# A change to a kernel

A Trainium2 kernel in Tile. Each change is traced through the code before it is run; then its result is given, and at the end why.

## The inputs

From the reference program:

~~~python
D_MODEL = 1024
BATCH = 1
SEQ = 2048
DEPTH = 1
DEC_BATCH = 8
DEC_SEQ = 4
PAST_LEN = 4096
PAGE_SIZE = 128
D_MIX = D_MODEL
N_HEADS_ATT = 8
HEAD_DIM = 64
D_ATT = N_HEADS_ATT * HEAD_DIM
N_GROUPS_SGU = 8
SGU_GROUP_DIM = 64
D_SGU = N_GROUPS_SGU * SGU_GROUP_DIM
CHUNK = 128
BRANCHES = ((128, 1), (512, 4), (2048, 16))
WINDOW = max(w for w, _ in BRANCHES)
Q_BLOCK = 128
N_BUCKETS = 32
MAX_DISTANCE = WINDOW
D_FF = -(-8 * D_MODEL // (3 * 256)) * 256
D_IN = 3 * D_ATT + 2 * D_SGU
EPS = 1e-6
NEG_INF = -1e30
kernel_name = "hymba_dilated_sgu_decoder_step"
_drawn_inputs = setup_inputs
def setup_inputs(seed: int = 0) -> dict:
    key = jax.random.key(seed)
    ks = jax.random.split(key, 20)
    wb = min(WINDOW, PAST_LEN)
    f32 = jnp.float32
    nrm = lambda k, shape: jax.random.normal(k, shape, dtype=f32)
    return {
        "x_prompt": nrm(ks[0], (BATCH, SEQ, D_MODEL)),
        "x_sample": nrm(ks[1], (DEC_BATCH, DEC_SEQ, D_MODEL)),
        "cache_k_win": nrm(ks[2], (DEPTH, DEC_BATCH, wb, N_HEADS_ATT, HEAD_DIM)),
        "cache_v_win": nrm(ks[3], (DEPTH, DEC_BATCH, wb, N_HEADS_ATT, HEAD_DIM)),
        "norm1_g": 1.0 + 0.02 * nrm(ks[4], (DEPTH, D_MODEL)),
        "w_in": nrm(ks[5], (DEPTH, D_MODEL, D_IN)) * D_MODEL ** -0.5,
        "sgu_ln_g": 1.0 + 0.02 * nrm(ks[6], (DEPTH, D_SGU)),
        "sgu_ln_b": 0.02 * nrm(ks[7], (DEPTH, D_SGU)),
        "sgu_w": nrm(ks[8], (DEPTH, N_GROUPS_SGU, CHUNK, CHUNK)) * CHUNK ** -0.5,
        "sgu_b": 1.0 + 0.02 * nrm(ks[9], (DEPTH, N_GROUPS_SGU, CHUNK)),
        "w_out": nrm(ks[10], (DEPTH, D_MIX, D_MODEL)) * D_MIX ** -0.5,
        "norm2_g": 1.0 + 0.02 * nrm(ks[11], (DEPTH, D_MODEL)),
        "w_gate": nrm(ks[12], (DEPTH, D_MODEL, D_FF)) * D_MODEL ** -0.5,
        "w_up": nrm(ks[13], (DEPTH, D_MODEL, D_FF)) * D_MODEL ** -0.5,
        "w_down": nrm(ks[14], (DEPTH, D_FF, D_MODEL)) * D_FF ** -0.5,
        "rel_bias": 0.5 * nrm(ks[15], (N_BUCKETS, N_HEADS_ATT)),
        "final_g": 1.0 + 0.02 * nrm(ks[16], (D_MODEL,)),
    }
def setup_inputs(seed=0):
    import zlib
    import numpy as np
    out = dict(_drawn_inputs(seed))
    spreads = {}
    factors = {'norm1_g': 2.871,
     'sgu_ln_g': 2.743,
     'sgu_ln_b': 2.849,
     'sgu_b': 4.716,
     'norm2_g': 4.571,
     'final_g': 2.854}
    for name, (base, spread) in spreads.items():
        noise = np.random.default_rng([zlib.crc32(name.encode()), seed]).standard_normal(out[name].shape)
        drawn = base * np.exp(spread * noise) if base else spread * noise
        out[name] = jnp.asarray(drawn.astype(out[name].dtype))
    for name, factor in factors.items():
        out[name] = (out[name] * factor).astype(out[name].dtype)
    return out
~~~

## The kernel

This version passes the check below. Parts that the changes do not touch are left out, as marked.

~~~python
import math
from contextlib import ExitStack
import numpy as np
import concourse.bass as bass
import concourse.tile as tile
from concourse import mybir
from concourse._compat import with_exitstack
from concourse.masks import make_identity
F32 = mybir.dt.float32
F32R = mybir.dt.float32r
AF = mybir.ActivationFunctionType
OP = mybir.AluOpType
# ... lines 13 to 16 left out
P = 128
T = 2048
NT = T // P
D = 1024
KD = D // P
H = 8
C = 64
# ... lines 24 to 29 stand in the diff
WB = 2048
EPS = 1e-6
BIG = 3.0e38
SL = 352
RUN = P // NT
def dap(t, offset, pattern):
    return bass.AP(tensor=t.tensor, offset=t.offset + offset, ap=pattern)
class Plan:
    PHASES = ("early", "exp", "low", "scores", "turn", "mid", "values", "out", "misc", "store")
    def __init__(self):
        self.events = []
        self.n = 0
    def at(self, step, phase, fn, *args):
        self.events.append((step, self.PHASES.index(phase), self.n, fn, args))
        self.n += 1
    def run(self, end):
        now = sorted((v for v in self.events if v[0] < end), key=lambda v: v[:3])
        self.events = [v for v in self.events if v[0] >= end]
        for v in now:
            v[3](*v[4])
@with_exitstack
def hymba_step(ctx: ExitStack, tc: tile.TileContext, A: dict, O: dict):
    nc = tc.nc
    sync, act, dve, pool, pe = nc.sync, nc.scalar, nc.vector, nc.gpsimd, nc.tensor
# ... lines 54 to 60 stand in the diff
    pool_ = {}
    ring = [0, 1]
    def ps_s():
        return psum_s.tile([P, 2, 512], F32, name="ps_s", tag="s", bufs=2)
    def bank(which):
        return psum.tile([P, 512], F32, name="ps_%s%d" % ("ttoo"[which], which), tag="b%d" % which, bufs=1)
    def ps_m(which=None):
        if which is None:
            turn[3] = which = (turn[3] + 1) % 4
        return pool_["pm"].tile([P, 512], F32, name="ps_m%d" % which, tag="m%d" % which, bufs=1)
    def ps_o():
        turn[1] ^= 1
        return bank(2 + turn[1])
# ... lines 74 to 83 left out
    cat_d = dram.tile([D + DA, T], F32, name="cat_d")
    f_d = dram.tile([H, 2, T], F32, name="f_d")
    l12_d = dram.tile([H, 768], F32, name="l12_d")
    l3_d = dram.tile([H, 256], F32, name="l3_d")
    b_d = dram.tile([H, P, 768], F32, name="b_d")
# ... lines 89 to 98 stand in the diff
        return consts.tile([P, width], F32, name=tag, tag=tag, bufs=bufs)[:rows]
    def split_sb(hi, lo, src, eng_hi=None, eng_lo=None):
        if eng_hi is None:
            act.activation(hi, src, AF.Copy)
# ... lines 103 to 105 left out
    def newton(r, v):
        dve.reciprocal(r, r)
        if r.shape[-1] == 1:
            dve.tensor_scalar(v, v, r, r, op0=OP.mult, op1=OP.mult)
            dve.tensor_scalar(v, v, -0.5, 1.5, op0=OP.mult, op1=OP.add)
            dve.tensor_scalar(r, r, v, None, op0=OP.mult)
            return
        dve.tensor_mul(v, v, r)
        dve.tensor_mul(v, v, r)
        dve.tensor_scalar(v, v, -0.5, 1.5, op0=OP.mult, op1=OP.add)
        dve.tensor_mul(r, r, v)
# ... lines 117 to 122 left out
    at = plan.at
    ctx.enter_context(tc.manual_schedule(engines={ET.PE, ET.DVE, ET.Activation, ET.Pool, ET.SP}))
    rp = right.enter_context(tc.tile_pool(name="rp", bufs=1, side="right"))
    def zn_tile():
        return rp.tile([P, 512], F32, name="zn", tag="zn", bufs=3)
    def pair_tile(dtype=F32R):
        return rp.tile([P, 2, 512], dtype, name="pair", tag="pair", bufs=2)
    def wide_tile(name):
        return rp.tile([P, 4, 512], F32R, name=name, tag="wide", bufs=2)
    def raw_tile():
        return rp.tile([P, 512], F32, name="raw", tag="raw", bufs=RAW)
    RAW = 3
    xp = left.enter_context(tc.tile_pool(name="xp", bufs=8))
    wp = left.enter_context(tc.tile_pool(name="wp", bufs=8))
# ... lines 137 to 152 left out
    ORDER = ("qkugv", "ugqkv")
    COL = {"q": 0, "k": DA, "v": 2 * DA, "u": 3 * DA, "g": 4 * DA}
    W = {}
    def w_load(n):
        half, ki, k = n // (5 * KD), n // KD % 5, n % KD
        c0 = COL[ORDER[half][ki]]
# ... lines 159 to 162 left out
        wh = wp.tile([P, 512], F32R, name="wh", tag="wh")
# ... lines 164 to 166 left out
        r, k, wh = W.pop((n, "r")), n % KD, W[n][0]
        wl = wp.tile([P, 512], F32R, name="wl", tag="wl")
# ... lines 169 to 174 left out
    xn = {}
# ... lines 176 to 179 left out
        xn[t] = xn["two"][:, z:z + 2]
# ... lines 181 to 183 left out
        act.activation(x, x, AF.Square, accum_out=ss[:, t:t + 1])
# ... lines 185 to 219 left out
        mask["xn"] = quad_tile()[0:2 * SR, 0:2]
# ... lines 221 to 240 left out
        wh, wl = W[(half * 5 + ki) * KD + k]
# ... lines 242 to 255 left out
        act.activation(z, ps, AF.Copy, scale=(rstdn if key == "q" else rstd)[:, t:t + 1])
# ... lines 257 to 294 left out
        act.activation(src, src, AF.Copy, scale=r)
# ... lines 296 to 454 left out
        pp, nm, _ = unit["p", bg]
# ... lines 456 to 458 left out
        pp, _, _ = unit.pop(("p", bg))
# ... lines 460 to 466 left out
        bi = b % 4
# ... lines 468 to 475 left out
        bi = b % 4
        unit["z1"] = z1 = sp.tile([P, 2, ST * H], F32R, name="z1", tag="z1", bufs=1)
        src = pT[:, 2, bi].rearrange("p t h -> p (t h)")
# ... lines 479 to 504 left out
    def sample_out_c(b):
        unit["ao"] = ao = zn_tile()[0:ST]
# ... lines 507 to 513 stand in the diff
            xT[t] = (xp.tile([P, KD, P], F32R, name="xh", tag="xh"), xp.tile([P, KD, P], F32R, name="xl", tag="xl"))
        sync.dma_start(r, A["x_promptT"][z * 512:(z + 1) * 512, t * P:(t + 1) * P].rearrange("(k p) t -> p k t", p=P))
    def x_half_split(t, z):
        ks = slice(z * 4, z * 4 + 4)
# ... lines 518 to 521 left out
    first = [("w", 0), ("x", 0, 0), ("w", 1), ("w", 2), ("w", 3), ("x", 1, 0), ("x", 2, 0), ("w", 4), ("x", 0, 1), ("w", 5), ("x", 1, 1),
# ... lines 523 to 539 left out
    for t, s0, s1 in ((4, -1, 1), (5, -1, 2), (6, 3, 7), (7, 4, 9)):
# ... lines 541 to 670 left out
    ro = right.enter_context(tc.tile_pool(name="ro", bufs=1, side="right", reuse_waits="tile"))
    hev_stack = ExitStack()
    hev = hev_stack.enter_context(tc.tile_pool(name="hev", bufs=1, side="right", reuse_waits="tile"))
    def hsmall(tag, width, bufs, rows=P):
        return ro.tile([P, width], F32, name=tag, tag=tag, bufs=bufs)[:rows]
    def row_tile(name):
        return ro.tile([P, D], F32, name=name, tag="row", bufs=2)
# ... lines 678 to 685 left out
        for nm, w_, parts in (("qh", 0, (0, 0)), ("k", 1, (0, 1)), ("ql", 0, (1, 1))):
# ... lines 687 to 695 left out
            t_ = d["vb"] = value_tile(2 * h + 1)
# ... lines 697 to 699 left out
        t_ = d["vp"] = value_tile(2 * h)
# ... lines 701 to 705 left out
            t_ = d["vb"] = value_tile(2 * h + 1)
# ... lines 707 to 722 left out
        k0 = max(0, n - 4)
# ... lines 724 to 727 left out
        c0 = 512 - n1 * P
# ... lines 729 to 737 left out
        d, st, n, s, c0, w = (it[x] for x in ("d", "st", "n", "s", "c0", "w"))
# ... lines 739 to 751 left out
        hh = grp["ph"][:, slots, :]
# ... lines 753 to 768 left out
        for lo, p, hi in it["lo"]:
# ... lines 770 to 788 left out
        dst = obs[h][:, G * 512:(G + 1) * 512]
# ... lines 790 to 834 left out
        def __init__(self, h, st, eng):
            self.h, self.st, self.eng = h, st["t"], eng
# ... lines 837 to 840 left out
        def b(self):
            self.p = pt = ps_a()
            for z in range(2):
                pe.matmul(pt[:, z * NT:(z + 1) * NT], self.m[:, z].rearrange("p r m -> p (r m)"), sel_n, start=True, stop=True)
# ... lines 845 to 847 left out
        def __init__(self, stats, n0=0, n1=NT):
            self.h, self.t, self.n0, self.n, self.eng = stats.h, stats.st[:, :, n0:n1], n0, n1 - n0, stats.eng
# ... lines 850 to 874 left out
        def turn(self, place=None):
            self.p = pt = (place or ps_a)()
            pe.transpose(pt[0:2 * self.n, 0:P], self.w.rearrange("p a t -> p (a t)"), ident)
        def store(self, place=None):
            n = 2 * self.n
            rows = place()[0:n, 0:P] if place else ap_.tile([2 * NT, P], F32, name="fr", tag="fr", bufs=2)[0:n]
# ... lines 881 to 890 left out
        for z, t_ in enumerate(mf[h, ch]):
            sync.dma_start(t_, dap(f_d, (h * 2 + z) * T + ch * 512, [[0, P], [1, 512]]))
    def merge(h, ch, eng, part=None):
# ... lines 894 to 935 left out
    def load(h):
        next(loads[h])
# ... lines 938 to 978 left out
        for (y, ph), fn in zip(steps, "abc"):
            at(y, ph, lambda fn=fn: getattr(d["s"], fn)())
        return d
    def weights_of(d, steps, n0=0, n1=NT):
        w = {}
        at(*steps[0], lambda: w.update(w=Weights(d["s"], n0, n1)))
        for (y, ph), fn in zip(steps, "weights_a weights_b weights_c weights_d weights_e turn store".split()):
# ... lines 986 to 1049 left out
    lo = low.enter_context(tc.tile_pool(name="lo", bufs=1, reuse_waits="tile"))
    hod = left.enter_context(tc.tile_pool(name="hod", bufs=1, reuse_waits="tile"))
    hv = left.enter_context(tc.tile_pool(name="hv", bufs=1, reuse_waits="tile"))
    ap_ = left.enter_context(tc.tile_pool(name="attn", bufs=2, reuse_waits="tile"))
# ... lines 1054 to 1057 left out
    FC = 2
    TOK = (0, 4, 1, 3, 5, 2, 6)
    def fraw():
        return pool_["fw"].tile([P, 512], F32, name="fr", tag="fr", bufs=8)
    def op_tile():
        t_ = pool_["fg"].tile([P, 2, 512], F32R, name="op", tag="op", bufs=8)
        return t_[:, 0], t_[:, 1]
    def wide_pair(name):
        t_ = rp.tile([P, 2, 1024], F32R, name=name, tag="wide", bufs=2)
        return t_[:, 0], t_[:, 1]
    def ob_pair(name):
        t_ = lo.tile([P, 2, 1024], F32R, name=name, tag="ob", bufs=2)
        return t_[:, 0], t_[:, 1]
    def square_tile():
        return pair_tile(F32).rearrange("p a b -> p (a b)")
    pieces = [(src, dst, b, q) for src, dst in (("cache_k", "ks"), ("cache_v", "vs")) for b in range(SB) for q in range(8)]
    def roll(n):
        for src, dst, b, q in pieces[:n]:
            r0, r1 = q * 256, min((q + 1) * 256, WB - ST)
            sync.dma_start(O[dst][b, r0:r1, :], A[src][b, ST + r0:ST + r1, :])
        del pieces[:n]
    clock = [0]
    due, seq = {}, []
    def later(n, fn, *args, ahead=False):
        due[clock[0] + n, not ahead, len(seq)] = (fn, args)
        seq.append(0)
    def tick():
        clock[0] += 1
        while due and min(due)[0] <= clock[0]:
            fn, args = due.pop(min(due))
            fn(*args)
    class Block:
        def __init__(self, b0, b1):
            self.b0, self.nt = b0, b1 - b0
            self.last = b1 == NT
            self.rows = [P] * self.nt + ([SR] if self.last else [])
            self.w = 64 + (SR // 2 // self.nt if self.last else 0)
            self.acc, self.wo, self.cat, self.late, self.h, self.open, self.s1 = {}, {}, {}, {}, {}, {}, {}
            self.half1, self.xn = {}, {}
        def place(self):
            self.X = []
            for nm in ("xh2", "xl2"):
                t_ = fc.tile([P, 6 * 28 * 64], F32R, name=nm, tag=nm)
                self.X.append(t_[:, 0:self.nt * 28 * self.w].rearrange("p (i n) -> p i n", i=self.nt))
# ... lines 1102 to 1108 stand in the diff
        if B.rows[i] == P:
            t0 = (B.b0 + i) * P
            sync.dma_start(x, A["x_prompt"][t0:t0 + P, :])
# ... lines 1112 to 1119 left out
    def split_wo(B, half, s, place, eng_lo=None):
        B.wo[half, s] = wh, wl = place(s)
# ... lines 1122 to 1129 left out
    def load_cat(B, i, a, b, place=None):
        t0 = (B.b0 + i) * P
# ... lines 1132 to 1135 left out
        for dst, r0, n in ((cl[:, a:b], a * P, b - a), (ch[:, m:b], D + (m - 4) * P, b - m)):
            sync.dma_start(dst.bitcast(F32), cat_d[r0:r0 + n * P, t0:t0 + P].rearrange("(s p) t -> p s t", p=P))
        B.late[i] = (ch, cl)
    def split_cat(B, i, a=0, b=KD, staged=raw_tile):
# ... lines 1140 to 1145 left out
        for y0, y1, src in ((a, min(m, b), cl[:, a:min(m, b)].bitcast(F32)), (m, b, x)):
# ... lines 1147 to 1171 left out
    def rms_b(s1, n, more=None):
        if more is not None:
            dve.tensor_scalar(s1[:n, 0:1], s1[:n, 0:1], more[:n], None, op0=OP.add)
        dve.tensor_scalar(s1[:n, 1:2], s1[:n, 0:1], 1.0 / D, EPS, op0=OP.mult, op1=OP.add)
        act.activation(s1[:n, 2:3], s1[:n, 1:2], AF.Sqrt)
    def rms_c(s1, n):
        v, r = s1[:n, 1:2], s1[:n, 2:3]
        newton(r, v)
        return r
    def norm2_half(B, i, junk=None):
        B.s1[i] = s1 = fl.tile([P, 4], F32, name="s1", tag="s1", bufs=6)
        act.activation(zn_tile() if junk is None else junk, B.acc[i][:, 0:512], AF.Square, accum_out=s1[:, 0:1])
    def norm2_square(B, i, junk):
        n = B.rows[i]
        s1 = B.s1.get(i)
        if s1 is not None:
            act.activation(B.X[0][:, i, 0:512] if junk is None else junk, B.acc[i][:, 512:1024], AF.Square, accum_out=s1[:, 3:4])
# ... lines 1189 to 1202 stand in the diff
            xn = B.xn.pop(i)
            pts = self.pts = []
            for kk in range(2):
                pt = ps_t()
                for k in range(4):
                    c0 = (kk * 4 + k) * P
                    pe.transpose(pt[:, k * P:k * P + n], xn[:n, c0:c0 + P], ident[:n, :n])
                pts.append(pt.rearrange("p (k t) -> p k t", k=4)[:, :, 0:n].rearrange("p k (z t) -> p z k t", z=2))
# ... lines 1211 to 1217 stand in the diff
        def first(self):
            hi, lo_ = self.to
            (b11, b12), (b21, b22) = ((p_[:, 0], p_[:, 1]) for p_ in self.pts)
            (t1, t2), (t3, t4) = ((s_[:, 0], s_[:, 1]) for s_ in self.sums)
            act.activation(t4, b12, AF.Copy)
# ... lines 1223 to 1239 left out
        for z, eng in enumerate((act, dve)):
# ... lines 1241 to 1246 left out
    def norm2_slot(B, k, order):
# ... lines 1248 to 1259 left out
        if cur is not None:
            s1, more = norm2_square(B, cur, zn_tile() if k == n and B.last else None)
        if x:
            x.second()
        if cur is not None:
            rms_b(s1, B.rows[cur], more)
            r = rms_c(s1, B.rows[cur])
        if x:
            x.third()
        if cur is not None:
            norm2_scale(B, cur, r)
# ... lines 1271 to 1304 stand in the diff
            eng.tensor_sub(d[1], d[3], d[0])
        else:
            d[5] = d[1]
            eng.tensor_sub(d[5], d[2], d[1])
    def keep(f, j):
        sync.dma_start(ab_d[f, j], ab[f][j])
# ... lines 1311 to 1347 stand in the diff
    wd = {}
    def split_down(f, eng_lo=None):
        wd[f % FC] = ob_pair("dw")
        split_sb(*wd[f % FC], raws.pop(("d", f)), eng_lo=eng_lo)
    def product(B, u, q):
# ... lines 1353 to 1357 left out
        wh, wl = ops[f, q]
# ... lines 1359 to 1385 left out
        elif q == 4:
            dve.tensor_add(c21, c21, ps)
            dve.tensor_add(c22, c21, u["s1"])
        elif q == 5:
            dve.tensor_add(c12, c12, ps)
# ... lines 1391 to 1397 stand in the diff
            for args in lows:
                if f + 1 < NF:
# ... lines 1400 to 1421 stand in the diff
        cs = slice(half * 512, (half + 1) * 512)
        for z in range(FC):
            dh, dl = wd[z]
            hh, hl, hs_ = h[z]
            if B.rows[i] == P:
                ts = slice(i * P, (i + 1) * P)
                pairs = ((hh[:, ts], dh), (hh[:, ts], dl), (hl[:, ts], dh))
            else:
                pairs = ((hs_, dh), (hs_, dl))
            for y, (l_, r_) in enumerate(pairs):
                pe.matmul(ps[0:nr], l_, r_[:, cs], start=(z == 0 and y == 0),
                          stop=(z == FC - 1 and y == len(pairs) - 1))
        dve.tensor_add(B.acc[i][0:nr, cs], B.acc[i][0:nr, cs], ps[0:nr])
    def down_unit(B, i, h):
        tick()
        for half in range(2):
            down_half(B, i, h, half, ps_o())
    def first_downs(B, i0, i1, h):
        halves = [(i, half, ps) for i in (i0, i1) for half, ps in ((0, ps_o()), (1, ps_m()))]
        for z in range(FC):
            dh, dl = wd[z]
            hh, hl, _ = h[z]
            for y, (i, half, ps) in enumerate(halves):
                if y % 2 == 0 and z:
                    tick()
                cs = slice(half * 512, (half + 1) * 512)
                ts = slice(i * P, (i + 1) * P)
                for x, (l_, r_) in enumerate(((hh[:, ts], dh), (hh[:, ts], dl), (hl[:, ts], dh))):
# ... lines 1450 to 1521 stand in the diff
    gain = []
    U0 = L + 7
    def last_head_free():
        hev_stack.close()
        pool_["fg"] = right.enter_context(tc.tile_pool(name="fg", bufs=8, side="right", reuse_waits="tile"))
# ... lines 1527 to 1554 left out
    plan.run(L + 2)
    pairs.close()
# ... lines 1557 to 1570 stand in the diff
    def half1_split(B, eng_lo, *ss):
        for s in ss:
# ... lines 1573 to 1576 left out
    def sources(B, f, *js):
        for j in js:
            if B.b0 == 0:
                load_quarter(f, j)
            else:
                load_source(f, j)
# ... lines 1583 to 1592 stand in the diff
            open_part(B, i, range(c * 4, c * 4 + 4), c == 0, c == 1)
    def second_phase(B, order, after=None):
        for k, i in enumerate(order):
            norm2_slot(B, k, order)
            B.half1[i] = ps = ps_o()
# ... lines 1598 to 1604 left out
        later(1, norm2_slot, B, len(order), order, ahead=True)
        last = {}
# ... lines 1607 to 1613 left out
    def first_block(B):
# ... lines 1615 to 1627 left out
        def factors():
            for ch in (2, 3):
                merge_load(h, ch)
            half1_load(*range(KD))
        def rest():
# ... lines 1633 to 1639 stand in the diff
        def root_ahead():
            t_ = fl.tile([P, 4], F32, name="s1", tag="s1", bufs=6)
            act.activation(t_[:, 0:1], ident[:, 0:1], AF.Sqrt)
        w = last_half["w"]
        for n, what in ((1, [(w.turn, lambda: ps_t(1)), (w.store, zn_tile)]), (2, [(split_cat, B, 3), (factors,)]),
# ... lines 1645 to 1665 left out
        B.banks = {i: y for y, i in enumerate(order)}
        B.place()
        tiles = [i for i in order if B.rows[i] == P]
# ... lines 1669 to 1679 left out
        for y, fn in enumerate(finals):
# ... lines 1681 to 1686 left out
        for fn in downs:
# ... lines 1688 to 1692 left out
    for bi, B in enumerate(blocks):
# ... lines 1694 to 1698 left out
            hs4 = consts.tile([P, 4, 2 * SR], F32R, name="hs4", tag="cats")
        nb = None if B.last else blocks[bi + 1]
        part = 4 if B.nt == 6 else 2
        units = [dict(f=0, a=0, b=part), dict(f=0, a=part, b=B.nt)] + [dict(f=f, a=0, b=B.nt) for f in range(1, NF)]
        rows = list(range(len(B.rows)))
        last_h = {}
        def one(u, q):
# ... lines 1706 to 1714 left out
            if f + 1 < NF:
                prepare(B, f + 1, q)
            if f + 2 < NF:
# ... lines 1718 to 1758 stand in the diff
    s = a.shape
# ... lines 1760 to 1765 stand in the diff
    large = me + (np.log(df / np.float32(me)) / np.float32(math.log(2048 / me)) * np.float32(16)).astype(np.int32)
    return np.where(dist < me, dist, np.minimum(large, 31))
def _count(d, branches):
    n = np.zeros(d.shape, np.int64)
# ... lines 1770 to 1805 left out
def _arrays(inp):
    f = {k: np.asarray(v) for k, v in inp.items()}
    x = _by_residue(f["x_prompt"].reshape(T, D), 0)
    a = {
# ... lines 1810 to 1815 left out
        "norm1_c": f["norm1_g"].reshape(KD, P).T,
        "w_in": f["w_in"][0],
        "sgu_ln_g": f["sgu_ln_g"],
        "sgu_ln_b": f["sgu_ln_b"],
        "sgu_wT": _by_residue(_by_residue(f["sgu_w"][0].transpose(2, 0, 1), 0), 2),
# ... lines 1821 to 1829 stand in the diff
    }
    a.update(_shape_constants())
    return {k: np.ascontiguousarray(v) for k, v in a.items()}
def kernel(**inputs):
# ... lines 1834 to 1836 left out
    arrays, A, O = {}, {}, {}
    for name, a in _arrays(inputs).items():
        arrays[f"in_{name}_dram"] = a
        A[name] = nc.dram_tensor(f"in_{name}_dram", a.shape, mybir.dt.from_np(a.dtype), kind="ExternalInput").ap()
    for name, shape in _OUT.items():
        O[name] = nc.dram_tensor(f"out_{name}_dram", shape, F32, kind="ExternalOutput").ap()
# ... lines 1843 to 1850 left out
~~~

## The check

Each version is built for the chip and then run in the instruction-level simulator with its race detector on. The run must end, and the outputs must be finite and agree with the reference within bounds. A version can fail by a data race, a semaphore race, a deadlock, NaN or inf, wrong values, a read of memory that it has not written, or a refusal by the build. The simulator fills memory that was never written with NaN and refuses most reads of bytes that still belong to an earlier tile. Tile gives a tile its slot at its first write; tiles of one tag take their slots in the order in which the code first writes them, while other ready work may be reordered; a deadlock over slots is found when the kernel is built.

## Change 1, to the kernel above

~~~diff
--- before.py
+++ after.py
@@ -24,6 +24,7 @@
 DA = 512
 FF = 2816
 NF = FF // P
+NJ = 10
 SB = 8
 ST = 4
 SR = SB * ST
@@ -54,7 +55,7 @@
     consts = ctx.enter_context(tc.tile_pool(name="consts", bufs=1))
     psum = ctx.enter_context(tc.tile_pool(name="psum", bufs=2, space=PSUM))
     dram = ctx.enter_context(tc.tile_pool(name="dram", bufs=1, space=DRAM))
-    left, low, right = ExitStack(), ExitStack(), ExitStack()
+    left, low, right, stay = ExitStack(), ExitStack(), ExitStack(), ExitStack()
     pairs = ExitStack()
     psum_s = pairs.enter_context(tc.tile_pool(name="psum_s", bufs=2, space=PSUM))
     turn = [0, 0, 0, 0]
@@ -89,10 +90,13 @@
     cs_d = dram.tile([SR, D], F32, name="cs_d")
     zs_d = dram.tile([3, SR, DA], F32, name="zs_d")
     ab_d = dram.tile([NF, 7, P, 512], F32, name="ab_d")
+    h_d = dram.tile([2 * NJ, 2, P, T // 2], F32, name="h_d")
+    t_d = dram.tile([NJ, 4, P, 512], F32, name="t_d")
+    x1_d = dram.tile([T, D], F32, name="x1_d")
+    xs1_d = dram.tile([SR, D], F32, name="xs1_d")
     ident = consts.tile([P, P], F32, name="ident")
     make_identity(nc, ident)
     g1c = consts.tile([P, KD], F32, name="g1c")
-    g2c = consts.tile([P, KD], F32, name="g2c")
     rstd = consts.tile([P, NT], F32, name="rstd")
     rstdn = consts.tile([P, NT], F32, name="rstdn")
     def small(tag, width, bufs, rows=P):
@@ -507,7 +511,6 @@
         act.activation(ao, unit["pa"][0:ST, :], AF.Copy)
         sync.dma_start(cs_d[b * ST:(b + 1) * ST, 0:DA], unit["ao"])
     sync.dma_start(g1c, A["norm1_c"])
-    sync.dma_start(g2c, A["norm2_c"])
     def x_half(t, z):
         xT[t, z] = r = sp.tile([P, DA], F32, name="kv", tag="kv", bufs=6).rearrange("p (k t) -> p k t", k=4)
         if z == 0:
@@ -1102,7 +1105,7 @@
             self.ops = [x.rearrange("p i (j k w) -> p i j k w", j=7, k=4) for x in self.X]
     def acc_tile(B, i):
         if i not in B.acc:
-            B.acc[i] = fc.tile([P, D], F32, name="acc%d" % i, tag="acc%d" % i)[0:P if B.rows[i] == P else 2 * SR]
+            B.acc[i] = fa.tile([P, D], F32, name="acc%d" % i, tag="acc%d" % i)[0:P if B.rows[i] == P else 2 * SR]
         return B.acc[i]
     def load_acc(B, i):
         x = acc_tile(B, i)
@@ -1189,14 +1192,14 @@
             return s1, s1[:, 3:4]
         s1 = fl.tile([P, 4], F32, name="s1", tag="s1", bufs=6)
         if n != P:
-            B.xn[i] = fc.tile([P, D], F32, name="xns", tag="acc5")
+            B.xn[i] = fa.tile([P, D], F32, name="xns", tag="acc5")
         act.activation(B.X[0][:, i, 0:D] if n == P else B.xn[i][:n], B.acc[i][:n], AF.Square, accum_out=s1[:n, 0:1])
         return s1, None
     def norm2_scale(B, i, r):
         n = B.rows[i]
         if n == P:
             B.xn[i] = square_tile()
-        act.activation(B.xn[i][:n], B.acc[i][:n], AF.Copy, scale=r)
+        dve.scalar_tensor_tensor(B.xn[i][:n], B.acc[i][:n], r, gain[0][:n], op0=OP.mult, op1=OP.mult)
     class Operands:
         def __init__(self, B, i):
             n = self.n = B.rows[i]
@@ -1211,7 +1214,7 @@
             if n == P:
                 self.to = [x[:, i, :, :, 0:64] for x in B.ops]
             else:
-                t_ = fc.tile([P, D], F32R, name="xst", tag="acc5")
+                t_ = fa.tile([P, D], F32R, name="xst", tag="acc5")
                 B.staged = [t_[:, z * 512:z * 512 + 28 * SR // 2] for z in range(2)]
                 self.to = [x.rearrange("p (j k c) -> p j k c", j=7, k=4) for x in B.staged]
             self.sums = [zn_tile()[:, 0:2 * 4 * (n // 2)].rearrange("p (j k t) -> p j k t", j=2, k=4) for _ in range(2)]
@@ -1271,34 +1274,28 @@
         if x:
             x.last()
     ab, ops = {}, {}
+    QUARTERS = (("w_gate", 0), ("w_up", 0), ("w_up", 1), ("w_gate", 1))
+    RAW_OF = {0: 0, 6: 2, 2: 3}
     def load_source(f, j):
         ab.setdefault(f, {})[j] = w_ = fraw()
-        sync.dma_start(w_, ab_d[f, j])
+        if j in RAW_OF:
+            src, kh = QUARTERS[RAW_OF[j]]
+            sync.dma_start(w_, A[src][f, kh])
+        else:
+            sync.dma_start(w_, ab_d[f, j])
     def load_quarter(f, q):
-        src, k0 = (("w_gate", 0), ("w_up", 0), ("w_up", 4), ("w_gate", 4))[q]
-        ab.setdefault(f, {})["q", q] = w_ = fraw()
-        sync.dma_start(w_.rearrange("p (k c) -> p k c", k=4),
-                       A[src][k0 * P:(k0 + 4) * P, f * P:(f + 1) * P].rearrange("(k p) c -> p k c", p=P))
-    def gained(f, q):
-        w_ = ab[f]["q", q]
-        k0 = (0, 0, 4, 4)[q]
-        if f < 2:
-            w4 = w_.rearrange("p (k c) -> p k c", k=4)
-            pool.tensor_mul(w4, w4, g2c[:, k0:k0 + 4].unsqueeze(2).broadcast_to([P, 4, P]))
-        for k in range(4 * (f > 1)):
-            kk = k + k0
-            act.activation(w_[:, k * P:(k + 1) * P], w_[:, k * P:(k + 1) * P], AF.Copy, scale=g2c[:, kk:kk + 1])
-        j = (0, 3, 6, 2)[q]
-        if j != 3:
-            ab[f][j] = w_
+        src, kh = QUARTERS[q]
+        w_ = fraw()
+        ab.setdefault(f, {})[(0, "q", 6, 2)[q]] = w_
+        sync.dma_start(w_, A[src][f, kh])
     def sums(f, j):
-        d, eng = ab[f], pool if f or j == 5 else dve
+        d, eng = ab[f], dve
         if j == 4:
             d["t"] = (raw_tile(), raw_tile()) if f == 0 else (lambda t_: (t_[:, 0], t_[:, 1]))(pair_tile(F32))
             d[4] = d["t"][0]
-            eng.tensor_sub(d[4], d[0], d["q", 1])
+            eng.tensor_sub(d[4], d[0], d["q"])
         elif j == 3:
-            d[3] = d["q", 1]
+            d[3] = d["q"]
             eng.tensor_add(d[3], d[3], d[6])
         elif j == 1:
             d[1] = d["t"][1]
@@ -1311,37 +1308,25 @@
     def high(f, j):
         ops[f, j] = op_tile()
         act.activation(ops[f, j][0], ab[f][j], AF.Copy)
-    def low_half(f, j):
+    def low_half(f, j, eng=None):
         hi, lo_ = ops[f, j]
-        (pool if f or j else dve).tensor_sub(lo_, ab[f][j], hi.bitcast(F32))
-    def both_halves(f, j):
-        high(f, j)
-        low_half(f, j)
-    FIRST_STAGES = (((gained, 0), (gained, 1)), ((gained, 2), (gained, 3), (sums, 4), (high, 0)),
-                    ((sums, 3), (low_half, 0), (keep, 0), (keep, 6)), ((sums, 1), (keep, 2), (keep, 4)),
-                    ((high, 1), (high, 2), (keep, 3), (keep, 1)), ((low_half, 1), (low_half, 2), (high, 3), (high, 4)),
-                    ((sums, 5), (low_half, 3), (low_half, 4), (high, 5)), ((high, 6), (low_half, 5), (keep, 5)), ((low_half, 6),))
-    ODD_STAGES = (((sums, 4), (sums, 3), (keep, 0)), ((sums, 1), (both_halves, 0), (keep, 6), (keep, 2)), ((both_halves, 1), (keep, 4)),
-                  ((both_halves, 2), (keep, 3)), ((both_halves, 3), (keep, 1)), ((sums, 5), (both_halves, 4)), ((both_halves, 5),),
-                  ((both_halves, 6), (keep, 5)), ())
-    EVEN_STAGES = ((), ((both_halves, 0), (keep, 3)), ((both_halves, 1), (keep, 1)), ((both_halves, 2),), ((both_halves, 3),),
-                   ((sums, 5), (both_halves, 4)), ((both_halves, 5),), ((both_halves, 6), (keep, 5)), ())
-    ODD_AHEAD = {5: ((gained, 0), (gained, 1)), 6: ((gained, 2), (gained, 3))}
-    EVEN_AHEAD = {3: ((gained, 0), (gained, 1)), 4: ((gained, 2), (gained, 3), (keep, 0)), 5: ((sums, 4), (sums, 3), (keep, 6)),
-                  6: ((sums, 1), (keep, 2), (keep, 4))}
+        (eng or pool).tensor_sub(lo_, ab[f][j], hi.bitcast(F32))
+    STAGES = (((sums, 4), (sums, 3), (high, 0)), ((sums, 1), (keep, 4), (keep, 1), (low_half, 0), (high, 1)), ((low_half, 1), (high, 2), (keep, 3)),
+              ((low_half, 2), (high, 3)), ((low_half, 3), (high, 4), (sums, 5)), ((low_half, 4), (high, 5), (keep, 5)),
+              ((low_half, 5), (high, 6)), ((low_half, 6),), ())
     def prepare(B, f, s):
         if B.b0 == 0:
-            for fn, j in (ODD_STAGES if f % 2 else EVEN_STAGES if f else FIRST_STAGES)[s]:
+            for fn, j in STAGES[s]:
                 fn(f, j)
             return
         for fn, j in ((low_half, s - 1), (high, s)):
             if 0 <= j < 7:
-                fn(f, j)
+                if fn is low_half and B.last and j in (1, 4):
+                    fn(f, j, dve)
+                else:
+                    fn(f, j)
         if s < 7 and f + 1 < NF:
             load_source(f + 1, s)
-    def ahead_of(f, s):
-        for fn, j in (ODD_AHEAD if f % 2 else EVEN_AHEAD).get(s, ()):
-            fn(f, j)
     def load_down(f):
         raws["d", f] = w_ = pool_["fd"]
         sync.dma_start(w_, A["w_down"][f * P:(f + 1) * P, :])
@@ -1391,7 +1376,8 @@
             u["g", 1] = silu_of(u, 1, c12)
         elif q == 6:
             if a == 0:
-                B.h[f % FC] = wide_pair("hw") + (hs4[:, f // FC % 2 * FC + f % FC] if B.last else None,)
+                w_ = (rp.tile([P, 2, 1024], F32, name="hr", tag="wide", bufs=2)[:, :, 0:B.nt * 64], None) if f < 2 * NJ else wide_pair("hw")
+                B.h[f % FC] = w_ + (hs4[:, f // FC % 2 * FC + f % FC] if B.last else None,)
             lows = hidden(B, u, 1, c22)
             dve.tensor_add(c21, c21, ps)
             lows += hidden(B, u, 0, c21)
@@ -1400,22 +1386,34 @@
                     later(1, dve.tensor_sub, *args)
                 else:
                     dve.tensor_sub(*args)
+            if f < 2 * NJ and b == B.nt:
+                c0 = B.b0 * 64
+                sync.dma_start(h_d[f].rearrange("q p t -> p q t")[:, :, c0:c0 + B.nt * 64], B.h[f % FC][0])
     def silu_of(u, z, c):
         g = bank(z)[:, 0:c.shape[-1]] if u["n"] else c
         act.activation(g, c, AF.Silu)
         return g
     def hidden(B, u, zz, c):
         f, a, b, g = u["f"], u["a"], u["b"], u["g", zz]
-        dve.tensor_mul(g, g, c)
         hh, hl, hs_ = B.h[f % FC]
-        g = g.rearrange("p (i w) -> p i w", w=B.w)
-        hi, lo_ = (v[:, a * P:b * P].rearrange("p (i z c) -> p i z c", z=2, c=64)[:, :, zz] for v in (hh, hl))
-        act.activation(hi, g[:, :, 0:64], AF.Copy)
-        lows = [(lo_, g[:, :, 0:64], hi.bitcast(F32))]
+        lows = []
+        if f < 2 * NJ:
+            g4, c4 = (v.rearrange("p (m q w) -> p m q w", q=2, w=B.w) for v in (g, c))
+            dst = hh.rearrange("p q (m z t) -> p m q z t", z=2, t=64)[:, a // 2:b // 2, :, zz]
+            dve.tensor_mul(dst, g4[:, :, :, 0:64], c4[:, :, :, 0:64])
+            g3, c3 = (v.rearrange("p (i w) -> p i w", w=B.w) for v in (g, c))
+            if B.last:
+                dve.tensor_mul(g3[:, :, 64:], g3[:, :, 64:], c3[:, :, 64:])
+        else:
+            dve.tensor_mul(g, g, c)
+            g3 = g.rearrange("p (i w) -> p i w", w=B.w)
+            hi, lo_ = (v[:, a * P:b * P].rearrange("p (i z c) -> p i z c", z=2, c=64)[:, :, zz] for v in (hh, hl))
+            act.activation(hi, g3[:, :, 0:64], AF.Copy)
+            lows = [(lo_, g3[:, :, 0:64], hi.bitcast(F32))]
         if B.last:
             hi, lo_ = (hs_[:, v * SR:(v + 1) * SR].rearrange("p (z i c) -> p z i c", z=2, i=B.nt)[:, zz, a:b] for v in range(2))
-            act.activation(hi, g[:, :, 64:], AF.Copy)
-            lows.append((lo_, g[:, :, 64:], hi.bitcast(F32)))
+            act.activation(hi, g3[:, :, 64:], AF.Copy)
+            lows.append((lo_, g3[:, :, 64:], hi.bitcast(F32)))
         return lows
     def down_half(B, i, h, half, ps):
         nr = P if B.rows[i] == P else 2 * SR
@@ -1450,72 +1448,206 @@
                     pe.matmul(ps, l_, r_[:, cs], start=(z == 0 and x == 0), stop=(z == FC - 1 and x == 2))
                 if z:
                     dve.tensor_add(B.acc[i][:, cs], B.acc[i][:, cs], ps)
-    def final_a(B, i, then=None):
-        n = B.rows[i]
-        y = square_tile()
-        if n == SR:
-            act.activation(y[0:SR], B.acc[i][SR:2 * SR], AF.Copy)
-            dve.tensor_add(B.acc[i][0:SR], B.acc[i][0:SR], y[0:SR])
+    def x1_store(B, i, nb):
+        t0 = (B.b0 + i) * P
+        sync.dma_start(x1_d[t0:t0 + P, :], B.acc[i])
+        if nb and i < len(nb.rows):
+            later(3, load_acc, nb, i)
+    def final_a(x, out):
+        n = x.shape[0]
         s1 = fl.tile([P, 4], F32, name="s1", tag="s1", bufs=6)
-        act.activation(y[:n], B.acc[i][:n], AF.Square, accum_out=s1[:n, 0:1])
+        act.activation(square_tile()[:n], x, AF.Square, accum_out=s1[:n, 0:1])
         later(1, rms_b, s1, n)
-        later(2, final_b, B, i, s1, then)
-    def final_b(B, i, s1, then):
-        n = B.rows[i]
-        x = B.acc[i][:n]
+        later(2, final_b, x, out, s1)
+    def final_b(x, out, s1):
+        n = x.shape[0]
         r = rms_c(s1, n)
-        dve.scalar_tensor_tensor(x, x, r, gain[0][:n], op0=OP.mult, op1=OP.mult)
-        later(1, final_store, B, i, then)
-    def final_store(B, i, then):
-        if B.rows[i] == P:
-            t0 = (B.b0 + i) * P
-            sync.dma_start(O["yp"][t0:t0 + P, :], B.acc[i])
-        else:
-            sync.dma_start(O["ys"], B.acc[i][0:SR])
-        if then:
-            later(1, *then)
-    def last_rows(B, h):
-        sa, va, ra, sb, vb, rb_ = (fl.tile([P, 4], F32, name="s1", tag="s1", bufs=6) for _ in range(6))
-        def squares(i, s_, c):
-            n = B.rows[i]
-            act.activation(square_tile()[:n], B.acc[i][:n], AF.Square, accum_out=s_[:n, c:c + 1])
-        def roots(s_, v, r, a, b):
-            dve.tensor_scalar(v[:, a:b], s_[:, a:b], 1.0 / D, EPS, op0=OP.mult, op1=OP.add)
-            act.activation(r[:, a:b], v[:, a:b], AF.Sqrt)
-        def scaled_row(i, r):
-            n = B.rows[i]
-            x = B.acc[i][:n]
-            dve.scalar_tensor_tensor(x, x, r[:n], gain[0][:n], op0=OP.mult, op1=OP.mult)
-            final_store(B, i, None)
+        dve.scalar_tensor_tensor(x, x, r, gain[1][:n], op0=OP.mult, op1=OP.mult)
+        later(1, sync.dma_start, out, x)
+    EVICTS = ((0, 0), (0, 0), (0, 1), (1, 1), (1, 1), (0, 1), (1, 0))
+    NS = 7 * NJ
+    TAIL = 3
+    class Down:
+        def __init__(self, p2):
+            self.p2 = p2
+            self.a, self.w, self.src, self.ops, self.acc, self.sq = {}, {}, {}, {}, {}, {}
+        def at(self, n):
+            return n // NS, n % NS // NJ, n % NJ
+        def fr(self):
+            return self.p2.tile([P, 512], F32, name="fr2", tag="fr2", bufs=10)
+        def b(self, j, y, z, place=None):
+            t_ = (place or self.fr)()
+            f = 2 * j + y
+            sync.dma_start(t_, A["w_down"][f * P:(f + 1) * P, z * 512:(z + 1) * 512])
+            return t_
+        def t(self, j, i):
+            t_ = self.fr()
+            sync.dma_start(t_, t_d[j, i])
+            return t_
+        def load(self, n):
+            if n >= 2 * NS:
+                return
+            hv, s, j = self.at(n)
+            for key, y, q in (((("a11", 0, 0),), (("a21", 0, 1), ("a12", 1, 0)), (("a22", 1, 1),)) + ((),) * 4)[s]:
+                self.a[key, j] = t_ = self.p2.tile([P, 512], F32, name=key, tag=key, bufs=NJ)
+                sync.dma_start(t_, h_d[2 * j + y, q, :, hv * 512:(hv + 1) * 512])
+            if hv == 0 and s == 0:
+                w = [self.b(j, 0, 0), self.b(j, 0, 1), self.b(j, 1, 1, raw_tile)]
+            elif hv == 0 and s == 2:
+                w = [self.t(j, 2), self.b(j, 0, 0)]
+            elif hv == 0 and s == 6:
+                w = [self.b(j, 1, 0), self.t(j, 1)]
+            else:
+                w = [(lambda: self.b(j, 0, 0), lambda: self.b(j, 1, 0), lambda: self.t(j, 1), lambda: self.t(j, 0),
+                      lambda: self.t(j, 2), lambda: self.b(j, 1, 1), lambda: self.t(j, 3))[s]()]
+            self.w[n] = w
+        def sums(self, n):
+            if n >= 2 * NS:
+                return
+            hv, s, j = self.at(n)
+            a11, a12, a21, a22 = (self.a.get((key, j)) for key in ("a11", "a12", "a21", "a22"))
+            w = self.w[n]
+            if hv == 0 and s == 0:
+                dve.tensor_sub(w[2], w[2], w[1])
+                dve.tensor_sub(w[1], w[1], w[0])
+                sync.dma_start(t_d[j, 2], w[2])
+                sync.dma_start(t_d[j, 0], w[1])
+            elif hv == 0 and s == 2:
+                pool.tensor_add(w[0], w[0], w[1])
+                sync.dma_start(t_d[j, 1], w[0])
+            elif hv == 0 and s == 6:
+                dve.tensor_sub(w[0], w[0], w[1])
+                sync.dma_start(t_d[j, 3], w[0])
+            self.src[n] = (a11, a12, None, a11, a21, a12, a22)[s]
+            if s == 1:
+                dve.tensor_sub(a21, a11, a21)
+            elif s == 2:
+                self.src[n] = x = zn_tile()
+                dve.tensor_sub(x, a22, a21)
+                dve.tensor_add(a11, a11, x)
+            elif s == 4:
+                dve.tensor_add(a12, a12, a21)
+            elif s == 5:
+                dve.tensor_sub(a12, a12, a22)
+        def split(self, n):
+            if n >= 2 * NS:
+                return
+            self.ops[n] = (hh, hl), (wh, wl) = op_tile(), op_tile()
+            h, w = self.src.pop(n), self.w.pop(n)[0]
+            act.activation(wh, w, AF.Copy)
+            act.activation(hh, h, AF.Copy)
+            pool.tensor_sub(wl, w, wh.bitcast(F32))
+            dve.tensor_sub(hl, h, hh.bitcast(F32))
+        def mats(self, n, ms=range(4)):
+            hv, s, j = self.at(n)
+            if j == 0 and 0 in ms:
+                if s == 0:
+                    self.Y = [(bank if hv else ps_m)(x) for x in range(4)]
+                elif s in (1, 3):
+                    self.Z = [(ps_m if hv else bank)(x) for x in range(4)]
+            banks = self.Z if s in (1, 3, 5) else self.Y
+            first, more = j == 0 and s in (0, 1, 3), s in (2, 4, 5, 6)
+            (hh, hl), (wh, wl) = self.ops[n]
+            for m in ms:
+                ts = slice(m * P, (m + 1) * P)
+                pe.matmul(banks[m], hh[:, ts], wh, start=first, stop=False, skip_group_check=more)
+                pe.matmul(banks[m], hh[:, ts], wl, start=False, stop=False, skip_group_check=more)
+                pe.matmul(banks[m], hl[:, ts], wh, start=False, stop=j == NJ - 1, skip_group_check=more)
+            self.banks = banks
+        def acc_loads(self, hv, q, y):
+            x = (wide_pair if q == 0 else ob_pair)("ac")
+            for z in range(2):
+                i = hv * 8 + (2 * y + z) * 2 + q
+                self.acc[i] = x[z].bitcast(F32)
+                sync.dma_start(self.acc[i], x1_d[i * P:(i + 1) * P, :])
+        def evict(self, hv, s, m, banks):
+            q, c = EVICTS[s]
+            cs = slice(c * 512, (c + 1) * 512)
+            x = self.acc[hv * 8 + 2 * m + q][:, cs]
+            dve.tensor_add(x, x, banks[m])
+        def final(self, i):
+            final_a(self.acc[i], O["yp"][i * P:(i + 1) * P, :])
+        def run(self):
+            for n in range(2 * NS - TAIL):
+                hv, s, j = self.at(n)
+                tick()
+                self.sums(n + 3)
+                self.split(n + 3)
+                self.load(n + 6)
+                if hv == 0 and s == 0 and j in (2, 4, 6, 8):
+                    self.acc_loads(0, (j - 2) // 4, j // 2 % 2 == 0)
+                if hv == 1 and s == 0 and j in (4, 5):
+                    self.acc_loads(1, 0, j - 4)
+                if hv == 1 and s == 1 and j in (4, 5):
+                    self.acc_loads(1, 1, j - 4)
+                if n % 3 == 0:
+                    roll(1)
+                self.mats(n)
+                if n >= NJ and j < 4:
+                    phv, ps_, _ = self.at(n - j - 1)
+                    self.evict(phv, ps_, j, self.prev)
+                    if ps_ == 5:
+                        self.final(phv * 8 + 2 * j)
+                    if ps_ == 6:
+                        self.final(phv * 8 + 2 * j + 1)
+                    if hv == 1 and s == 5:
+                        self.square_half(j)
+                if j == NJ - 1:
+                    self.prev = self.banks
+            self.tail()
+        def square_half(self, m):
+            x = self.acc[8 + 2 * m + 1][:, 512:]
+            self.sq[m] = s1 = self.p2.tile([P, 4], F32, name="sq", tag="sq", bufs=4)
+            act.activation(zn_tile(), x, AF.Square, accum_out=s1[:, 3:4])
+            pool.tensor_mul(x, x, gain[1][:, 512:])
+        def tail(self):
+            n0 = 2 * NS - TAIL
+            for _ in range(4):
+                tick()
+            for m in range(4):
+                for n in range(n0, 2 * NS):
+                    self.mats(n, (m,))
+                self.evict(1, 6, m, self.Y)
+                i = 8 + 2 * m + 1
+                x, s1 = self.acc[i], self.sq[m]
+                act.activation(zn_tile(), x[:, 0:512], AF.Square, accum_out=s1[:, 0:1])
+                rms_b(s1, P, s1[:, 3:4])
+                r = rms_c(s1, P)
+                dve.scalar_tensor_tensor(x[:, 0:512], x[:, 0:512], r, gain[1][:, 0:512], op0=OP.mult, op1=OP.mult)
+                act.activation(x[:, 512:], x[:, 512:], AF.Copy, scale=r)
+                for z in range(2):
+                    sync.dma_start(O["yp"][i * P:(i + 1) * P, z * 512:(z + 1) * 512], x[:, z * 512:(z + 1) * 512])
+    def second_part(B, h):
         m = len(B.rows) - 1
-        act.activation(ra[:, 3:4], ident[:, 0:1], AF.Sqrt)
-        dve.memset(sb, 1.0)
+        left.close()
+        gain.append(row_tile("final_g"))
+        d = Down(left.enter_context(tc.tile_pool(name="p2", bufs=1, reuse_waits="tile")))
+        for n in range(3):
+            d.load(n)
         first_downs(B, 0, 1, h)
-        squares(0, sa, 0)
-        squares(1, sa, 1)
+        d.sums(0)
+        d.split(0)
+        d.load(3)
         down_unit(B, m, h)
-        roots(sa, va, ra, 0, 2)
-        tick()
-        y = square_tile()
-        act.activation(y[0:SR], B.acc[m][SR:2 * SR], AF.Copy)
-        pool.tensor_add(B.acc[m][0:SR], B.acc[m][0:SR], y[0:SR])
-        newton(ra[:, 0:2], va[:, 0:2])
-        down_half(B, 2, h, 0, ps_o())
-        scaled_row(0, ra[:, 0:1])
-        down_half(B, 2, h, 1, ps_o())
-        squares(2, sb, 0)
-        squares(m, sb, 1)
-        scaled_row(1, ra[:, 1:2])
-        down_half(B, 3, h, 0, ps_m())
-        roots(sb, vb, rb_, 0, 2)
-        newton(rb_[:, 0:2], vb[:, 0:2])
-        down_half(B, 3, h, 1, ps_m())
-        squares(3, sb, 2)
-        scaled_row(2, rb_[:, 0:1])
-        roots(sb, vb, rb_, 2, 3)
-        newton(rb_[:, 2:3], vb[:, 2:3])
-        scaled_row(3, rb_[:, 2:3])
-        scaled_row(m, rb_[:, 1:2])
+        d.sums(1)
+        d.split(1)
+        d.load(4)
+        down_unit(B, 2, h)
+        d.sums(2)
+        d.split(2)
+        d.load(5)
+        down_unit(B, 3, h)
+        sync.dma_start(gain[1], dap(A["final_g"], 0, [[0, P], [1, D]]))
+        for i in range(m):
+            later(1 + i, x1_store, B, i, None)
+        def sample_final():
+            y = square_tile()
+            x = B.acc[m]
+            act.activation(y[0:SR], x[SR:2 * SR], AF.Copy)
+            dve.tensor_add(x[0:SR], x[0:SR], y[0:SR])
+            final_a(x[0:SR], O["ys"])
+        later(8, sample_final)
+        d.run()
     blocks = [Block(0, 6), Block(6, 12), Block(12, NT)]
     B = blocks[0]
     B.banks = (2, 0, 3, 4, 5, 2)
@@ -1557,14 +1689,15 @@
     pool_["pm"] = ctx.enter_context(tc.tile_pool(name="psum_m", bufs=1, space=PSUM, reuse_waits="tile"))
     plan.run(U0)
     left.close()
+    fa = stay.enter_context(tc.tile_pool(name="fa", bufs=1, reuse_waits="tile"))
     fc = left.enter_context(tc.tile_pool(name="fc", bufs=1, reuse_waits="tile"))
     pool_["fw"] = left.enter_context(tc.tile_pool(name="fw", bufs=1, reuse_waits="tile"))
     fl = right.enter_context(tc.tile_pool(name="fl", bufs=1, side="right", reuse_waits="tile"))
     h = H - 1
-    gain.append(row_tile("final_g"))
+    gain.append(row_tile("norm2_g"))
     pool_["fd"] = row_tile("fd")
     def acc_place(i):
-        return tuple(fc.tile([P, D], F32R, name="accm", tag="acc%d" % (i + z)).rearrange("p (s t) -> p s t", t=P) for z in range(2))
+        return tuple(fa.tile([P, D], F32R, name="accm", tag="acc%d" % (i + z)).rearrange("p (s t) -> p s t", t=P) for z in range(2))
     def both(*what):
         for fn, *args in what:
             fn(*args)
@@ -1583,10 +1716,8 @@
     def first_operands(B):
         for y in range(9):
             later(1 + y, prepare, B, 0, y)
-        if B.b0 == 0:
-            for y in (5, 6):
-                later(5 + y, ahead_of, 1, y)
-        later(6, load_down, 0)
+        if B.last:
+            later(6, load_down, 0)
     def open_unit(B, i):
         for c in range(2):
             tick()
@@ -1633,7 +1764,7 @@
             for ch in (2, 3):
                 merge(h, ch, pool)
                 merge_store(h, ch, ch + 1)
-            sync.dma_start(gain[0], dap(A["final_g"], 0, [[0, P], [1, D]]))
+            sync.dma_start(gain[0], dap(A["norm2_r"], 0, [[0, P], [1, D]]))
         def first_half(i):
             open_end(B, i)
             norm2_half(B, i, B.X[0][:, i, 0:512])
@@ -1718,41 +1849,39 @@
                 if bi == 0 and f:
                     if q in (0, 2):
                         sources(B, f + 2, q, q + 1)
-                if bi == 0:
-                    ahead_of(f + 2, q)
             elif nb:
                 for s in {(0, 2): (0, 1), (0, 4): (2, 3), (1, 3): (4, 5), (1, 5): (6, 7)}.get((f + 2 - NF, q), ()):
                     load_wo(0, s, fraw)
                 if f + 1 == NF and q > 0:
                     split_wo(nb, 0, q - 1, lambda s: op_tile())
-            if f + 1 < NF and q in (1, 3, 5)[:(1, 3, 3 if f < 2 else 2)[bi]]:
+            if f + 1 < NF and q in (1, 4)[:(1, 2, 0)[bi]]:
                 roll(1)
-            if f % 2 == 0 and q == 6:
-                split_down(f, dve if bi == 0 and f == 0 else None)
+            down = B.last or f >= 2 * NJ
+            if down and f % 2 == 0 and q == 6:
+                split_down(f, dve if B.last else None)
                 load_down(f + 1)
             elif f % 2 == 1 and q == 3:
-                split_down(f)
-                if f + 1 < NF:
+                if down:
+                    split_down(f, dve if B.last else None)
+                if f + 1 < NF and (B.last or f + 1 == 2 * NJ):
                     load_down(f + 1)
-        def downs_of(pair, a, b):
-            for i in rows[a:b]:
-                down_unit(B, i, pair)
         for n, u in enumerate(units):
             u["n"] = n
             for q in range(7):
                 one(u, q)
-                if u["f"] % 2 == 0 and u["f"] > 0 and 3 <= q < 6:
-                    downs_of((B.h[0], B.h[1]), *((0, 2), (2, 4), (4, 9))[q - 3])
+                if B.last and u["f"] % 2 == 0 and u["f"] > 0 and q == 4:
+                    down_unit(B, len(rows) - 1, (B.h[0], B.h[1]))
         pair = (B.h[0], B.h[1])
         if B.last:
-            last_rows(B, pair)
+            second_part(B, pair)
         else:
             last = ([4] if nb.last else []) + [i for i in rows if not (nb.last and i == 4)]
             downs = [lambda B=B, pair=pair: first_downs(B, last[0], last[1], pair)]
             downs += [lambda B=B, pair=pair, i=i: down_unit(B, i, pair) for i in last[2:]]
-            finals = [lambda B=B, nb=nb, i=i: final_a(B, i, (load_acc, nb, i) if i < len(nb.rows) else None) for i in last]
+            finals = [lambda B=B, nb=nb, i=i: x1_store(B, i, nb) for i in last]
     roll(len(pieces))
     left.close()
+    stay.close()
     low.close()
     right.close()
 def _by_residue(a, axis, back=False):
@@ -1760,6 +1889,9 @@
     two = (NT, RUN) if back else (RUN, NT)
     a = a.reshape(s[:axis] + (s[axis] // P,) + two + s[axis + 1:])
     return np.ascontiguousarray(np.swapaxes(a, axis + 1, axis + 2)).reshape(s)
+def _by_slice(w):
+    w = w.reshape(2, KD // 2, P, NF, P).transpose(3, 0, 2, 1, 4)
+    return np.ascontiguousarray(w).reshape(NF, 2, P, KD // 2 * P)
 def _bucket(dist):
     me = 16
     df = np.maximum(dist, 1).astype(np.float32)
@@ -1821,9 +1953,9 @@
         "sgu_wsT": f["sgu_w"][0][:, :ST, :ST].transpose(2, 0, 1),
         "sgu_bT": _by_residue(f["sgu_b"][0].T, 0),
         "w_out": f["w_out"][0],
-        "norm2_c": f["norm2_g"].reshape(KD, P).T,
-        "w_gate": f["w_gate"][0],
-        "w_up": f["w_up"][0],
+        "norm2_r": f["norm2_g"].reshape(1, D),
+        "w_gate": _by_slice(f["w_gate"][0]),
+        "w_up": _by_slice(f["w_up"][0]),
         "w_down": f["w_down"][0],
         "rel_bias": f["rel_bias"],
         "final_g": f["final_g"].reshape(1, D),
~~~

### Trace

1. Hunks in order.
- `NJ = 10` and a `stay` stack are added.
- DRAM tiles `h_d`, `t_d`, `x1_d`, `xs1_d` are added. `g2c` and its load go.
- `acc*`, `xns` and `xst` move from pool `fc` to `fa`.
- `norm2_scale` becomes a DVE multiply by `r` and `gain[0]`.
- `load_source`, `load_quarter`, `sums` and `STAGES` are reworked.
- Hidden products for f < 20 go to an F32 tile on tag "wide", then to `h_d`.
- `last_rows` is replaced by class `Down` and `second_part`.
- `gain[0]` now holds norm2_g, loaded in `rest`.
- `load_down`, `split_down` and `down_unit` calls are narrowed.
- Host arrays change through `_by_slice`.

2. Host layout. `reshape(2, KD // 2, P, NF, P).transpose(3, 0, 2, 1, 4)` gives [f, kh, p, k, c], flattened to 512 = (k c). Row kh·512+k·128+p is what the old load fetched. `A[src][f, kh]` is [128, 512] and fits `fraw()`. This matches.

3. Is the norm2 gain applied exactly once? The weights are raw now, and every row goes through `norm2_scale`, with `[:n]` covering the 32 sample rows. Operands are SBUF, and `r` is [n,1]. The row DMA uses `[[0, P], [1, D]]` on a [1, D] input. Its place is in `rest`. The exact step of `rest` relative to the first `norm2_scale` is in left-out lines, so nothing is claimed from it.

4. Weight sums. `load_quarter` stores keys 0, "q", 6, 2. Stage 0 computes d4 = d0−q, then d3 = q+d6 in place, after q was read. Stage 1 computes d1 = d3−d0 and keeps 4 and 1. `low_half 1` is at stage 2. `sums 5` overwrites d1 at stage 4, after those readers. Kept slices are 4, 1, 3, 5. `RAW_OF` supplies 0 (gate, half 0), 6 (up, half 1) and 2 (gate, half 1). All seven sources are covered. Stage 0 needs the quarters 0, "q" and 6 of f = 0 loaded; those calls are left out.

5. Does `op` have room? At step q the live tiles are 7−q of f and q+1 of f+1, which is 8, against `bufs=8`. `fraw`: tile 0 is last read at stage 1, tiles 3 and 2 at stage 4, tile 6 at stage 7. That is no later than in `EVEN_STAGES`.

6. Hidden layout. For nt = 6, unit a=0, b=4: `g4` is [P, 2, 2, 64] and `dst` is m in 0:2, all q, one zz, t of 64. Shapes agree. Unit a=4, b=6 takes m 2:3. For the last block part = 2, so a//2 and b//2 stay exact. Column m·128+z·64+t of half q is tile 2m+q. The store offset is `c0 = B.b0 * 64` = 0, 384, 768; widths 384, 384, 256 fill 1024. It is issued after both `hidden` calls and only at `b == B.nt`. The DVE operand pair stays `g`, `c`, so the PSUM input count does not grow.

7. Which f reach which path? Blocks 0 and 1: at f=19, q=3, `load_down(20)` is issued; f=20 q=6 splits 20 and loads 21; f=21 q=3 splits 21. The final pair is then f=20, 21, whose `B.h` is `wide_pair`, so `hl` is not None there. For the last block, sample rows take a `down_unit` at q=4 of f = 2, 4, …, 20, before `B.h[0]` is replaced at q=6. The pair (20, 21) comes in `second_part`. That branch uses only `hs_`, so the `None` low half is never indexed. The `hs4` slots alternate 0,1 and 2,3. A guard for the two f=0 units is not printed; the condition on q=6 had the same reach before.

8. Is the seven-product form right? Take a with row q and column y, b with row y and column z.
- s=0: a11·b11. t2 = b22−b12, t0 = b12−b11.
- s=1: a12·b21, with a21 ← a11−a21.
- s=2: x = a22−a21 = a21+a22−a11 in original terms, times t2+b11. a11 ← a21+a22.
- s=3: that sum times t0.
- s=4: (a11−a21)·t2, with a12 ← a12+a11−a21.
- s=5: a12 less a22, times b22.
- s=6: a22·(b21−t1).

Y accumulates s = 0, 2, 4, 6; Z is s=1, then s=3 plus s=5. `EVICTS` gives c11 = P1+P2; c12 = (P1+P6)+(P5+P3); c22 = P5+(P1+P6+P7); c21 adds a22·(b21−T2) to P1+P6+P7. These are the four blocks of Winograd's form. For hv = 1 the w list b11, b21, t1, t0, t2, b22, t3 agrees with it.

9. PSUM. `first = j == 0 and s in (0, 1, 3)` starts a bank. The later s accumulate with start False; the Trainium skill on PSUM states that a matmul without first_mm adds where the bit is set, and DVE reads leave the bits alone. Each [P, 512] tile owns a whole bank, so no other group clears them. Eviction runs at j<4 of the next s, when the other set is being written: s=1 evicts Y while Z fills. At hv 0→1, Y is in ps_m and its s=6 sums are read during n=70..73 while new Y is in bank. New Z takes ps_m at n=80, after those reads. Old Z was read at n=60..63, before bank is taken at n=70.

10. Slots in `Down`. `load(n+6)` follows `split(n+3)`: at most three items wait. For s=0 or 2 that is 6 of 10 `fr2`; raw is 3 of 3, with the oldest released by `sums(n+3)` printed earlier. Operands for n..n+3 take 8 of 8 `op`, all earlier users released by `mats(n-1)`. A tags have 10 buffers: hv 1's a11 for j loads at trip 64+j, its last reader split at 27+j; a12 at 74+j against 47+j; a22 at 84+j against 57+j. No first write waits on a later line.

11. Row accumulators. hv 0 loads at j = 2, 4 give q=0, y=0,1; j = 6, 8 give q=1. First eviction is at n=10. hv 1 reuses "wide" at n=74, 75; hv 0's q=0 finals start at 60..63 and store by 66. "ob" is reused at 84, 85; its finals start at 70..73 and store by 76. Rows 12–15 reach `x1_d` at ticks 1..4, read from n=74.

12. Tail. Trips run to n=136, s=6 j=6, so all four s=5 evictions ran at 130..133. `square_half(j)` runs in s=5 after the s=4 eviction, when c22 is final. It squares, then multiplies by the gain; the tail adds the first half's square in `rms_b` and scales both halves. `sq` holds four. The four ticks would drain any pending stores.

13. Memory. `gain[1]` is a third "row" tile with two slots; its first write follows the last reads of `gain[0]` and `fd`. `left.close()` drops fc and fw: 2·43008+16384 = 102400 bytes. `p2` takes 4·20480+20480 = 102400, plus four small `sq` tiles (64 bytes unpadded, 128 if padded to 32). `g2c` returned 32. The excess is about a hundred bytes at most; the remaining total cannot be formed from printed lines. `fa` opens before `fc` and closes after it, so nesting holds.

14. `x1_store` reads acc, and `load_acc` three ticks later takes the same tag; that first write waits for the store. `t_d`, `h_d` and `x1_d` are pool tiles, so their write-then-read orders are tracked.

15. Weighing: no printed line leads to a fault. The riskiest new access is the accumulation onto evicted banks; its sums are kept by `first = j == 0 and s in (0, 1, 3)` with the bank alternation. Residual doubt lies in the unseen step of `rest` and in a hundred bytes of space. The forecast is a pass.

Verdict before the run: it passes the check (chance of passing: 79 in 100).

### Result

The version passed the check. It also gave the right result on a Trainium2 chip.

## Why change 1 passed

A near version deadlocked:

~~~text
DeadlockException: Deadlock detected!
Tile raw_22515 (needed by I-22516, InstDMACopy from kernel.py::1481) is waiting for a slot of tag 'raw' (without tag= or offset=, a tile's tag is its name) of pool 'rp' (bufs=3); all of that tag's slots are held by raw_22459, raw_22467, raw_22475.
If the tiles on a line above must be live at the same time, raise bufs= for their tag or give some of them another tag.
  line 1976, in kernel: with tile.TileContext(nc) as tc:
~~~

From that version to this one (the hunks that bear on the fault; 2 others are left out):

~~~diff
--- before.py
+++ after.py
@@ -1568,8 +1568,10 @@
         def final(self, i):
             final_a(self.acc[i], O["yp"][i * P:(i + 1) * P, :])
-        def run(self, start):
+        def run(self):
             for n in range(2 * NS - TAIL):
                 hv, s, j = self.at(n)
                 tick()
+                self.sums(n + 3)
+                self.split(n + 3)
                 self.load(n + 6)
                 if hv == 0 and s == 0 and j in (2, 4, 6, 8):
@@ -1581,7 +1583,4 @@
                 if n % 3 == 0:
                     roll(1)
-                if n >= start:
-                    self.sums(n + 3)
-                    self.split(n + 3)
                 self.mats(n)
                 if n >= NJ and j < 4:
@@ -1627,15 +1626,15 @@
             d.load(n)
         first_downs(B, 0, 1, h)
-        d.load(3)
         d.sums(0)
         d.split(0)
+        d.load(3)
         down_unit(B, m, h)
-        d.load(4)
         d.sums(1)
         d.split(1)
+        d.load(4)
         down_unit(B, 2, h)
-        d.load(5)
         d.sums(2)
         d.split(2)
+        d.load(5)
         down_unit(B, 3, h)
         sync.dma_start(gain[1], dap(A["final_g"], 0, [[0, P], [1, D]]))
~~~

The tag that the message names is "raw", with `RAW = 3`. In half 0, s=0, each `load` takes one raw tile through `self.b(j, 1, 1, raw_tile)`. Its last uses stand in `sums`: `dve.tensor_sub(w[2], w[2], w[1])` and the store `sync.dma_start(t_d[j, 2], w[2])`.

`load(0)` to `load(2)` fill three of three slots. Here `d.sums(0)` stands before `d.load(3)`, so the fourth raw tile waits only on work issued earlier. In the loop `self.sums(n + 3)` stands before `self.load(n + 6)`, so again only three are held.

The near version put `d.load(3)` before `d.sums(0)`. Its message shows raw_22515 waiting while raw_22459, raw_22467 and raw_22475 hold all slots. Likely these are the tiles of loads 3, 0, 1 and 2. The release stood later in the code: deadlock at build. Its loop, with `load(n + 6)` ahead of `sums(n + 3)`, had the same fault (not run).

The deciding rule comes from the message and the code: three slots, and `tc.manual_schedule`, which keeps SP in code order, so that the store which frees the oldest raw tile stays behind the load that needs its slot. A build deadlock gives no program, so it says nothing of a chip; the passing version also gave the right result on one.

The trace in hindsight. The forecast was right. Step 10 decided it: "raw is 3 of 3, with the oldest released by `sums(n+3)` printed earlier" is the order that the near version lacked. Step 15 ranked PSUM accumulation as riskiest, while that run broke on raw slots.

One step is false. Step 11: rows 12–15 "read from n=74". `acc_loads(1, 0, 0)` at n=74 reads rows 8 and 10; rows 12 and 14 are read at n=75, 13 and 15 at n=85. The conclusion stands.

Steps 3, 4 and 7 left calls in unprinted lines open, and step 13 a space total; the pass settles these for the build. No step examined `skip_group_check=more`.

To carry over. When a change prefetches tiles of a tag with few slots and `manual_schedule` fixes the engines' order, count the tiles held at each load, and check that the call with the last read of the oldest one stands earlier in the code than the load that needs its slot, in the lead-in as well as the loop.
